# A change to a kernel

A Trainium2 kernel in Tile. Each change is traced through the code before it is run; then its result is given, and at the end why.

## The inputs

From the reference program:

~~~python
D_MODEL = 1024
BATCH = 1
SEQ = 256
DEPTH = 2
GRID_W = 64
CTX_LEN = 256
N_BRANCH = 3
BRANCH_WIDTH = D_MODEL // 2
RET_HEADS = 4
RET_HEAD_DIM = BRANCH_WIDTH // RET_HEADS
RET_WIDTH = RET_HEADS * RET_HEAD_DIM
RET_CHUNK = 128
LRU_WIDTH = BRANCH_WIDTH
LRU_BLOCKS = 8
LRU_BLOCK = LRU_WIDTH // LRU_BLOCKS
LRU_CONV = 4
LRU_CONV_PAD_LEFT = 1
LRU_C = 8.0
ATT_HEAD_DIM = 64
ATT_Q_HEADS = BRANCH_WIDTH // ATT_HEAD_DIM
ATT_KV_HEADS = 2
ATT_GROUP = ATT_Q_HEADS // ATT_KV_HEADS
ATT_WIDTH = ATT_Q_HEADS * ATT_HEAD_DIM
ATT_KV_WIDTH = ATT_KV_HEADS * ATT_HEAD_DIM
Q_BLOCK = 128
ROPE_THETA = 10000.0
D_FF = 256 * ((8 * D_MODEL // 3 + 255) // 256)
MACARON_WEIGHT = 0.5
N_SUB = 3
NORM_EPS = 1e-6
IN_SIZES = (RET_WIDTH, RET_WIDTH, RET_WIDTH, RET_WIDTH, LRU_WIDTH, LRU_WIDTH,
            ATT_WIDTH, ATT_KV_WIDTH, ATT_KV_WIDTH, N_BRANCH * D_MODEL)
D_IN = sum(IN_SIZES)
kernel_name = 'hybrid_retention_rglru_gqa_prefix_dit'
~~~

The reference program's inputs, by name, type and shape:

~~~text
x: float32 [1, 256, 1024]
c: float32 [1, 1024]
ctx: float32 [1, 256, 1024]
c_ctx: float32 [1024]
w_mod: float32 [2, 1024, 9216]
b_mod: float32 [2, 9216]
norm_g: float32 [2, 3, 1024]
ffn_w_in: float32 [2, 2, 1024, 5632]
ffn_w_out: float32 [2, 2, 2816, 1024]
w_in: float32 [2, 1024, 6912]
ret_decay_logit: float32 [2, 2, 4]
ret_norm_g: float32 [2, 512]
lru_conv_w: float32 [2, 4, 512]
lru_conv_b: float32 [2, 512]
lru_w_a: float32 [2, 2, 8, 64, 64]
lru_b_a: float32 [2, 2, 512]
lru_w_x: float32 [2, 2, 8, 64, 64]
lru_b_x: float32 [2, 2, 512]
lru_lambda: float32 [2, 2, 512]
attn_q_norm_g: float32 [2, 64]
attn_k_norm_g: float32 [2, 64]
w_branch: float32 [2, 3, 512, 1024]
w_out: float32 [2, 1024, 1024]
final_norm_g: float32 [1024]
~~~

## The kernel

This version passes the check below. Parts that the changes do not touch are left out, as marked.

~~~python
import math
from contextlib import ExitStack
import concourse.bass as bass
import concourse.tile as tile
from concourse import mybir
from concourse._compat import with_exitstack
F32 = mybir.dt.float32
F32R = mybir.dt.float32r
I32 = mybir.dt.int32
AF = mybir.ActivationFunctionType
ALU = mybir.AluOpType
AX = mybir.AxisListType
PSUM = bass.MemoryType.PSUM
P = 128
D = 1024
KD = D // P
SEQ = 256
CTX = 256
TOK = SEQ + CTX
DEPTH = 2
D_FF = 2816
KF = D_FF // P
RW = 512
EPS = 1e-6
C_RQ, C_RK, C_RV, C_RG = 0, 512, 1024, 1536
C_LX, C_LZ, C_AQ, C_AK, C_GT = 2048, 2560, 3072, 3584, 3840
K_SCALE = float(128 ** -0.5)
A_SCALE = 0.125
GELU_C = 0.044715
GELU_K = math.sqrt(2.0 / math.pi)
DW = 384
SW = 224
MA, MB = 4, 13
NA, NB = 2, 4
LAG = 3
TH = 72
JS, NF = 10, 2
RL, RM, RA = (0.8, 0.8), (0.8, 0.8), (1.33, 2.4)
_PLAIN = ["ret_decay_logit", "ret_norm_g", "attn_q_norm_g", "attn_k_norm_g", "final_norm_g"]
class Cols:
    def __init__(self, t, lo):
        self.t, self.lo = t, lo
    def __getitem__(self, key):
        c = key[-1]
        return self.t[(*key[:-1], slice(c.start - self.lo, (TOK if c.stop is None else c.stop) - self.lo))]
class Net:
    def __init__(self, ctx, tc, a, out):
        self.tc, self.nc, self.a, self.out = tc, tc.nc, a, out
        self.hold = []
        pool = lambda name, **k: ctx.enter_context(tc.tile_pool(name=name, bufs=1, **k))
        self.cp = pool("const")
        self.xp = pool("resid")
        self.wp = pool("weights")
        self.bp = pool("big")
        self.tp = pool("temps")
        self.sp = pool("small")
        self.ps = pool("psum", space=PSUM)
    def big(self, name, dt=F32, shape=None):
        return self.bp.tile(shape or [P, 4, 512], dt, tag="b8", name=name, bufs=11)
    def pair(self, name, lo, dt=F32):
        if lo:
            t = self.big(name, dt, [P, 2, 4, TOK - lo])
            return [Cols(t[:, i], lo) for i in range(2)]
        return [self.big(f"{name}{i}", dt) for i in range(2)]
    def tmp(self, name, shape=None, dt=F32):
        return self.tp.tile(shape or [P, 512], dt, tag="t2", name=name, bufs=9)
    def tiny(self, name, shape, dt=F32):
        return self.sp.tile(shape, dt, tag="ti", name=name, bufs=18)
    def mm_ps(self, name, shape=None):
        return self.ps.tile(shape or [P, 512], F32, tag="mm", name=name, bufs=4)
    def mx_ps(self, name, shape=None):
        return self.ps.tile(shape or [P, 512], F32, tag="mx", name=name, bufs=3)
    def sm_ps(self, name, shape=None):
        return self.ps.tile(shape or [P, 512], F32, tag="sm", name=name, bufs=1)
    def after_hold(self):
        es = ExitStack()
        for ins in self.hold:
            es.enter_context(self.tc.issue_after(ins))
        return es
    def wload(self, src, k0, nk, early=False):
        nc = self.nc
        n = src.shape[2]
        raw = self.wp.tile([P, 1024], F32, tag="raw", name="raw", bufs=4)
        if early:
            whl = self.big("whl", F32R, [P, 2, 1024])
            wh, wl = whl[:, 0], whl[:, 1]
        else:
            wh = self.wp.tile([P, 1024], F32R, tag="wh", name="wh", bufs=3)
            wl = self.wp.tile([P, 1024], F32R, tag="wl", name="wl", bufs=3)
        nc.sync.dma_start(raw[:, :nk * n], src[:, k0:k0 + nk].rearrange("p k n -> p (k n)"))
        with self.after_hold():
            nc.scalar.copy(wh[:, :nk * n], raw[:, :nk * n])
            nc.vector.tensor_tensor(wl[:, :nk * n], raw[:, :nk * n],
                                    wh[:, :nk * n].bitcast(F32), op=ALU.subtract)
        v = lambda t: t[:, :nk * n].rearrange("p (k n) -> p k n", k=nk)
        return v(wh), v(wl)
    def ffn_in(self, l, f, c):
        return self.a["ffn_in"][l, f, c]
    def gate_w(self, l, n, d):
        return self.a["w_in128"][l, 8 + n * KD + d]
    def mm3(self, out, ah, al, bh, bl, first, last):
        mm = self.nc.tensor.matmul
        mm(out, lhsT=ah, rhs=bh, start=first, stop=False)
        mm(out, lhsT=ah, rhs=bl, start=False, stop=False)
        mm(out, lhsT=al, rhs=bh, start=False, stop=last)
    def split(self, hi, lo, src):
        self.nc.scalar.copy(hi, src)
        self.nc.vector.tensor_tensor(lo, src, hi.bitcast(F32), op=ALU.subtract)
# ... lines 109 to 124 left out
    def softplus(self, out, v, n):
        nc = self.nc
        ts, tt, stt = nc.vector.tensor_scalar, nc.vector.tensor_tensor, nc.vector.scalar_tensor_tensor
        mk = lambda nm, dt=F32: self.sp.tile([P, n], dt, tag="spt", name=nm, bufs=10)
# ... lines 129 to 156 left out
    def constants(self):
        nc, a, cp = self.nc, self.a, self.cp
        cst = cp.tile([P, P + SW + DW], F32, name="cst")
        nc.scalar.dma_start(cst[:, 0:P + SW], a["k_const"][:, 0:P + SW])
        self.ident, self.sel, self.dist = cst[:, 0:P], cst[:, P:P + SW], cst[:, P + SW:]
        self.ones = cp.tile([P, P], F32, name="ones")
        nc.vector.memset(self.ones, 1.0)
        self.tiny_b = cp.tile([P, 1], F32, name="tiny_b")
        nc.vector.memset(self.tiny_b, 2.0 ** -100)
    def cond(self):
        nc, a = self.nc, self.a
        c = self.cp.tile([P, 16], F32, name="cc")
        nc.sync.dma_start(c, a["cc"])
        th = self.tiny("cth", [P, 16])
        nc.scalar.activation(th, c, AF.Tanh, scale=0.5)
        nc.vector.scalar_tensor_tensor(th, th, 1.0, c, op0=ALU.add, op1=ALU.mult)
        self.s_col = self.cp.tile([P, 2, KD], F32, name="s_col")
        nc.vector.tensor_scalar(self.s_col, th.rearrange("p (v k) -> p v k", v=2), 0.5, None, op0=ALU.mult)
        self.s_mod = self.cp.tile([P, KD, 32], F32, name="s_mod")
        nc.vector.memset(self.s_mod, 0.0)
        nc.vector.tensor_copy(self.s_mod[:, :, 0:2], self.s_col.rearrange("p v k -> p k v"))
    def load_x(self):
        nc, a = self.nc, self.a
        self.x = [self.xp.tile([P, TOK], F32, tag=f"x{d}", name=f"x{d}") for d in range(KD)]
        st = {}
        def load(d):
            nc.sync.dma_start(self.x[d], a["xT"][d])
        return st, load, lambda d: self.sumsq(d, st, 0, TOK)
    def mod_params(self, l, dma):
        t = self.cp.tile([P, 96], F32, tag="modp", name="modp", bufs=2)
        dma(t, self.a["modp"][l])
        return t[:, 0:72], t[:, 72:96]
    def layer_params(self, l):
# ... lines 190 to 193 left out
        t2 = cp.tile([P, 44], F32, tag="lrup", name="lrup", bufs=2)
        dma(t2, a["lrup"][l])
        self.lru_p = t2
        hb = cp.tile([P, 16], F32, tag="lruh", name="lruh", bufs=2)
        nc.vector.tensor_scalar(hb, t2[:, 20:36], 0.5, None, op0=ALU.mult)
        self.lru_hb = hb
        v = cp.tile([P, 16], F32, tag="spv", name="spv", bufs=2)
        z = cp.tile([P, 8], F32, tag="spz", name="spz", bufs=2)
# ... lines 202 to 204 left out
        spo = cp.tile([P, 16], F32, tag="spo", name="spo", bufs=2)
        self.softplus(spo, v, 16)
        f = cp.tile([P, 36], F32, tag="spf", name="spf", bufs=2)
# ... lines 208 to 211 left out
        g = cp.tile([P, 128], F32, tag="qkg", name="qkg", bufs=1)
# ... lines 213 to 217 left out
        tb = cp.tile([P, 2, 2, 2, 64], F32, tag="attb", name="attb", bufs=1)
# ... lines 219 to 228 left out
    def mod_out(self, part, s, q, n, src, bmod, ng, coef):
        nc = self.nc
        c = s * 24 + part * 8 + q
        bias = bmod[:, c:c + n].unsqueeze(2).broadcast_to([P, n, 2])
        o = self.cp.tile([P, n, 2], F32, tag=f"mod{part}{n}", name="mod_o", bufs=4 if n == 2 else 3)
        nc.vector.tensor_tensor(o, src, bias, op=ALU.add)
        if part == 1:
            g = ng[:, s * 8 + q:s * 8 + q + n].unsqueeze(2).broadcast_to([P, n, 2])
            nc.vector.scalar_tensor_tensor(o, o, 1.0, g, op0=ALU.add, op1=ALU.mult)
        elif part == 2:
            nc.vector.tensor_scalar(o, o, coef, None, op0=ALU.mult)
        return o
    def mod_first(self, part, i):
        nc = self.nc
        pr = self.mx_ps("modrow", [P, 256])
        w = self.a["w_mod256"][part * 4 + i]
        step = 2 if part else (4 if i == 1 else 8)
        for q in range(4):
            if 2 * q % step == 0:
                raw = (self.big("mraw", F32, [P, 8, 256]) if step == 8 else
                       self.wp.tile([P, 4, 256], F32, tag="raw", name="mraw", bufs=4) if step == 4 else
                       self.xp.tile([P, 2, 256], F32, tag=f"h{'hl'[q % 2]}{2 * i + q // 2}", name="mraw"))
                nc.sync.dma_start(raw, w[:, 2 * q:2 * q + step])
            for k in range(2):
                g = 2 * (q % 2) + k
                nc.tensor.matmul(pr[32 * g:32 * g + 32, :], lhsT=self.s_mod[:, 2 * q + k, :], rhs=raw[:, 2 * q % step + k],
                                 start=q < 2, stop=q >= 2, tile_position=(0, 32 * g))
        return pr
    def mod_first_out(self, part, i, pr, bmod, ng, tab):
        nc = self.nc
        row = self.tmp("mrow", [P, 256])
        nc.scalar.copy(row, pr)
        pt = self.sm_ps("modt", [P, 2, 4, 32])
        for j in range(2):
            nc.tensor.transpose(pt[:, j].rearrange("p g c -> p (g c)"), row[:, j * P:(j + 1) * P], self.ident)
        m = self.tiny("modm", [P, 2, 2])
        nc.vector.tensor_reduce(m, pt[:, :, :, 0:2].rearrange("p j g v -> p j v g"), AX.X, ALU.add)
        o = self.mod_out(part, 0, 2 * i, 2, m, bmod, ng, 1.0)
        for j in range(2):
            tab["BA"[part]][2 * i + j] = o[:, j]
        return o
    def start(self, bm, ng, tab):
        nc = self.nc
        mm = nc.tensor.matmul
        with self.tc.manual_schedule(engines={e.engine for e in (nc.tensor, nc.sync)}):
            st, load, square = self.load_x()
            prs, xa, ws = {}, [], []
            bs = self.cp.tile([P, KD, 4], F32R, name="bs")
            hold = []
            def products(part, i):
                prs[part, i] = self.mod_first(part, i)
            def scale(i):
                self.mod_first_out(1, i, prs[1, i], bm, ng, tab)
                t = self.big("xa", F32R, [P, 2, 2, TOK])
                xa.extend([t[:, 0], t[:, 1]])
                for d in (2 * i, 2 * i + 1):
                    for c, v in self.halves(0):
                        A, x = tab["A"][d][:, v:v + 1], self.x[d][:, c:c + 256]
                        hi, lo = (xa[d][:, e, c:c + 256] for e in range(2))
                        nc.scalar.activation(hi, x, AF.Copy, scale=A)
                        nc.vector.scalar_tensor_tensor(lo, x, A, hi.bitcast(F32), op0=ALU.mult, op1=ALU.subtract)
            def shift(i):
                for c, v in self.halves(0):
                    for d in (2 * i, 2 * i + 1):
                        hold[:] = self.modulate(d, r[:, c:c + 256], tab, c, v)
            def weights(i):
                ws.append(self.wload(self.a["ffn_first"], 2 * i, 2, early=True))
            def blocks(i, js):
                for j in js:
                    for k in range(2):
                        w = [t[:, k, j * P:(j + 1) * P] for t in ws[i]]
                        x = xa[2 * i + k]
                        self.mm3(ps[j], w[0], w[1], x[:, 0], x[:, 1], i + k == 0, i + k == 4)
            def fifth(i):
                for k in (2 * i, 2 * i + 1):
                    self.mm3(pb, wb[0][:, k], wb[1][:, k], self.hh[k], self.hl[k], k == 0, k == KD - 1)
            def table(i):
                o = self.mod_first_out(0, i, prs[0, i], bm, ng, tab)
                k = slice(2 * i, 2 * i + 2)
                self.split(bs[:, k, 0:2], bs[:, k, 2:4], o)
            warm = self.tmp("warm")
            nc.vector.memset(warm, 0.0)
            def busy(n):
                pw = self.mx_ps("warm")
                for _ in range(n):
                    mm(pw, lhsT=warm[:, 0:P].bitcast(F32R), rhs=warm.bitcast(F32R), start=True, stop=True)
            busy(10)
            products(1, 0)
            load(0)
            load(1)
            weights(0)
            scale(0)
            busy(8)
            ps = [self.mm_ps("pa") for _ in range(4)]
            for i in range(1, 4):
                blocks(i - 1, (0,))
                products(1, i)
                load(2 * i)
                load(2 * i + 1)
                weights(i)
                blocks(i - 1, (1, 2))
                for d in (2 * i - 2, 2 * i - 1):
                    square(d)
                scale(i)
                if i == 3:
                    self.h_tiles()
                    products(0, 0)
                blocks(i - 1, (3,))
            for d in (6, 7):
                square(d)
            blocks(3, (0,))
            products(0, 1)
            ms = self.token_ms(st, 0, 4)
            blocks(3, (1,))
            products(0, 2)
            wb = self.wload(self.ffn_in(0, 0, KF), 0, KD)
            table(0)
            r = self.tmp("rs")
            nc.scalar.copy(r, self.rstd_bcast(ms))
            table(1)
            products(0, 3)
            blocks(3, (2,))
            shift(0)
            table(2)
            shift(1)
            blocks(3, (3,))
            table(3)
            pb = self.mx_ps("pb")
            shift(2)
            shift(3)
            fifth(0)
            fifth(1)
            fifth(2)
            pt = self.mx_ps("beta", [4, 512])
            for k in range(KD):
                for e in range(2):
                    mm(pt, lhsT=bs[:, k], rhs=ws[k // 2][e][:, k % 2], start=k + e == 0, stop=k + e == KD)
            row = self.tmp("brow", [4, 512])
            nc.scalar.copy(row, pt)
            fifth(3)
            pt = self.sm_ps("betat", [P, 4, 2, 2])
            for j in range(4):
                nc.tensor.transpose(pt[:, j].rearrange("p e v -> p (e v)"), row[:, j * P:(j + 1) * P],
                                    self.ident[0:4, 0:4])
        beta = self.tiny("beta", [P, 4, 2])
        nc.vector.tensor_reduce(beta, pt.rearrange("p j e v -> p j v e"), AX.X, ALU.add)
        ths = []
        for j in range(4):
            th = self.tmp("th")
            nc.vector.tensor_tensor(th, ps[j], r, op=ALU.mult)
            for c, v in self.halves(0):
                nc.scalar.activation(th[:, c:c + 256], th[:, c:c + 256], AF.Silu, bias=beta[:, j, v:v + 1])
            ths.append(th)
        self.hold = hold
        return ths, pb
    def mod(self, l, s, coef, bmod, ng, parts=(0, 1, 2), tab=None):
        tab = tab or {n: [None] * KD for n in "ABG"}
        b0, nb = 2 * parts[0], 2 * len(parts)
        box = {}
        def step(b, j):
            nc = self.nc
            if not box:
                box["S"] = self.cp.tile([P, 2, 96], F32, tag="modS", name="modS", bufs=1)
            if j == 0:
                box["acc"] = [self.tmp(f"macc{v}") for v in range(2)]
            raw = self.wp.tile([P, 2, 512], F32, tag="raw", name="mraw", bufs=4)
            nc.sync.dma_start(raw, self.a["w_mod512"][l, s * 6 + b, :, 2 * j:2 * j + 2])
            for k in range(2):
                for v in range(2):
                    sc, acc = self.s_col[:, v, 2 * j + k:2 * j + k + 1], box["acc"][v]
                    if j + k == 0:
                        nc.vector.tensor_scalar(acc, raw[:, k], sc, None, op0=ALU.mult)
                    else:
                        nc.vector.scalar_tensor_tensor(acc, raw[:, k], sc, acc, op0=ALU.mult, op1=ALU.add)
            if j < 3:
                return
            for v in range(2):
                t = self.tmp("mtr")
                nc.vector.transpose(t, box["acc"][v])
                nc.vector.tensor_reduce(box["S"][:, v, 16 * (b - b0):16 * (b - b0) + 16],
                                        t.rearrange("p (b i) -> p b i", i=32), AX.X, ALU.add)
            if b < b0 + nb - 1:
                return
            n = 4 * nb
            mp = self.sm_ps("modp", [P, 2, n])
            S = box["S"][:, :, 0:16 * nb].rearrange("p v (t m) -> p v t m", m=4)
            for m in range(4):
                nc.tensor.matmul(mp, lhsT=self.sel[:, 96 - 32 * m:224 - 32 * m], rhs=S[:, :, :, m],
                                 start=m == 0, stop=m == 3)
            for i, part in enumerate(parts):
                o = self.mod_out(part, s, 0, 8, mp[:, :, 8 * i:8 * i + 8].rearrange("p v t -> p t v"), bmod, ng, coef)
                for d in range(KD):
                    tab["BAG"[part]][d] = o[:, d]
                tab["BAG"[part] + "t"] = o
        return tab, [lambda b=b, j=j: step(b, j) for b in range(b0, b0 + nb) for j in range(4)]
    def pump(self, n=1):
        with self.after_hold():
            for _ in range(min(n, len(self.bg))):
                self.bg.pop(0)()
    def drain(self, tab):
        while self.bg and not all(all(t is not None for t in tab[n]) for n in "ABG"):
            self.pump()
    def halves(self, lo):
        return [(c, 1 - i) for i, c in enumerate((0, CTX)) if c >= lo]
    def sumsq(self, d, st, c0, c1):
        nc = self.nc
        sq = st["sq"][d] if d in st.setdefault("sq", {}) else self.tmp("sq")
        st["sq"][d] = sq
        if d == 0:
            st["acc"] = sq
        nc.scalar.activation(sq[:, c0:c1], self.x[d][:, c0:c1], AF.Square)
        if 0 < d < KD - 1:
            nc.vector.tensor_tensor(st["acc"][:, c0:c1], st["acc"][:, c0:c1], sq[:, c0:c1], op=ALU.add)
        if d == KD - 1:
            st["last"] = sq
    def update(self, d, ps, tab, c0, c1, st, nlo):
        G = tab["G"][d]
        for c, v in self.halves(0):
            if c0 <= c < c1:
                self.nc.vector.scalar_tensor_tensor(
                    self.x[d][:, c:c + 256], ps[:, c:c + 256], G[:, v:v + 1], self.x[d][:, c:c + 256],
                    op0=ALU.mult, op1=ALU.add)
        if st is not None:
            self.sumsq(d, st, max(c0, nlo), c1)
    def rstd_bcast(self, v):
        nc = self.nc
        n = v.shape[1]
        y = self.rsqrt(v, [P, n])
        dg = self.tmp("dg", [P, n, P])
        for t in range(n):
            nc.vector.tensor_scalar(dg[:, t], self.ident, y[:, t:t + 1], None, op0=ALU.mult)
        r = self.mx_ps("rb", [P, n * P])
        mm = nc.tensor.matmul(r, lhsT=self.ones, rhs=dg.rearrange("p t n -> p (t n)"), start=True, stop=True)
        self.last_pe = mm.ins
        return r
    def token_ms(self, st, c, nt=2):
        nc = self.nc
        sp = self.sm_ps("ssq", [P, nt])
        for t in range(nt):
            for n in ("acc", "last"):
                mm = nc.tensor.matmul(sp[:, t:t + 1], lhsT=st[n][:, c + t * P:c + (t + 1) * P],
                                      rhs=self.ones[:, 0:1], start=n == "acc", stop=n == "last")
        self.last_pe = mm.ins
        v = self.tiny("rv", [P, nt])
        nc.vector.tensor_scalar(v, sp, 1.0 / D, EPS, op0=ALU.mult, op1=ALU.add)
        return v
    def h_tiles(self):
        self.hh = [self.xp.tile([P, TOK], F32R, tag=f"hh{d}", name=f"hh{d}") for d in range(KD)]
        self.hl = [self.xp.tile([P, TOK], F32R, tag=f"hl{d}", name=f"hl{d}") for d in range(KD)]
    def modulate(self, d, r, tab, c, v):
        nc = self.nc
        sl = slice(c, c + 256)
        A, B = (tab[n][d][:, v:v + 1] for n in "AB")
        h1, h2 = self.hh[d][:, sl], self.hl[d][:, sl]
        if d % 2 == 0:
            self.hn = self.tmp("hn", [P, 2, 256])
        t = self.hn[:, d % 2]
        nc.vector.scalar_tensor_tensor(t, self.x[d][:, sl], A, r, op0=ALU.mult, op1=ALU.mult)
        i1 = nc.scalar.activation(h1, t, AF.Identity, bias=B)
        i2 = nc.vector.scalar_tensor_tensor(h2, t, B, h1.bitcast(F32), op0=ALU.add, op1=ALU.subtract)
        return [i1.ins, i2.ins]
    def finish(self, tiles, tab, lo, st, nxt):
        nlo = nxt["lo"] if nxt else CTX
        if nxt:
            self.drain(nxt["tab"])
            self.h_tiles()
        ps = {d: self.mm_ps("pl") for d, _ in tiles}
        marks = []
        for c, v in self.halves(lo):
            n = 0
            for d, mms in tiles:
                for mm in mms(ps[d], c, c + 256):
                    with ExitStack() as es:
                        for at, ins in marks:
                            if n >= at:
                                es.enter_context(self.tc.issue_after(ins))
                        mm()
                    n += 1
                self.update(d, ps[d], tab, c, c + 256, st, nlo)
# ... lines 508 to 513 left out
    def ahead_tiles(self, nxt):
        self.drain(nxt["tab"])
        self.xs = []
        for i in range(0, 2 * KD, 6):
            n = min(6, 2 * KD - i)
            t = self.big("xs", F32R, [P, n, TOK - CTX + 2])
            self.xs += [t[:, k] for k in range(n)]
            self.split(t[:, 0::2, 0:2], t[:, 1::2, 0:2], nxt["tab"]["Bt"][:, i // 2:(i + n) // 2])
    def scale_ahead(self, d, nxt):
        A = nxt["tab"]["A"][d][:, 0:1]
        hi, lo = (self.xs[2 * d + i][:, 2:] for i in range(2))
        x = self.x[d][:, CTX:]
        self.nc.scalar.activation(hi, x, AF.Copy, scale=A)
        self.nc.vector.scalar_tensor_tensor(lo, x, A, hi.bitcast(F32), op0=ALU.mult, op1=ALU.subtract)
    def finish_ahead(self, tiles, tab, lo, st, nxt):
        nc = self.nc
        self.h_tiles()
        with self.tc.manual_schedule(engines={nc.tensor.engine}):
# ... lines 532 to 537 left out
            pss = [self.mm_ps(name) for _, name in self.pre]
            def blocks(ks):
                for k in ks:
                    for ((wh, wl), _), ps in zip(self.pre, pss):
                        self.mm3(ps[:, CTX - 2:], wh[:, k], wl[:, k], self.xs[2 * k], self.xs[2 * k + 1],
                                 k == 0, k == KD - 1)
# ... lines 544 to 554 left out
    def preload(self, items):
        self.pre = [(self.wload(src, 0, KD, early=True), name) for src, name in items]
    def proj_first(self, lo):
        pss = [self.mm_ps(name) for _, name in self.pre]
        mm = self.nc.tensor.matmul
        for sl in [slice(c, c + 256) for c, _ in self.halves(lo)]:
            for i in range(2):
                for ((wh, wl), _), ps in zip(self.pre, pss):
                    for k in range(KD):
                        if i:
                            mm(ps[:, sl], lhsT=wh[:, k], rhs=self.hl[k][:, sl], start=False, stop=k == KD - 1)
                            continue
                        for w in (wh, wl):
                            mm(ps[:, sl], lhsT=w[:, k], rhs=self.hh[k][:, sl], start=k == 0 and w is wh, stop=False)
        return pss
    def proj(self, src, lo, name, bank=None):
        wh, wl = self.wload(src, 0, KD)
        ps = (bank or self.mm_ps)(name)
        for k in range(KD):
            self.mm3(ps[:, lo:], wh[:, k], wl[:, k], self.hh[k][:, lo:], self.hl[k][:, lo:], k == 0, k == KD - 1)
        return ps
    def proj_tok(self, src, ts, name):
        n = src.shape[2]
        nk = 1024 // n
        ps = {t: self.mm_ps(name, [P, n]) for t in ts}
        mm = self.nc.tensor.matmul
        for k0 in range(0, KD, nk):
            wh, wl = self.wload(src, k0, nk)
            for k in range(nk):
                kk = k0 + k
                for t in ts:
                    sl = slice(t * P, (t + 1) * P)
                    mm(ps[t], lhsT=self.hh[kk][:, sl], rhs=wh[:, k], start=kk == 0, stop=False)
                    mm(ps[t], lhsT=self.hh[kk][:, sl], rhs=wl[:, k], start=False, stop=False)
                    mm(ps[t], lhsT=self.hl[kk][:, sl], rhs=wh[:, k], start=False, stop=kk == KD - 1)
        return ps
    def ffn_items(self, l, f):
        return [(self.ffn_in(l, f, o + j), "p" + "ab"[o > 0]) for j in range(2) for o in (0, KF)]
    def hidden(self, l, f, j, lo, first, out):
        nc = self.nc
        pa, pb, th = first.get(j, (None, None, None))
        bank = self.mx_ps if j == 2 and not first else None
        if th is None:
            if pa is None:
                pa = self.proj(self.ffn_in(l, f, j), lo, "pa", bank)
            th = self.tmp("th")
            nc.scalar.activation(th[:, lo:], pa[:, lo:], AF.Silu)
        if pb is None:
            pb = self.proj(self.ffn_in(l, f, KF + j), lo, "pb", bank)
        nc.vector.tensor_tensor(th[:, lo:], th[:, lo:], pb[:, lo:], op=ALU.mult)
        self.split(out[:, 0], out[:, 1], th[:, lo:])
        if j >= 2:
            self.pump(2 if len(self.bg) > TH or j % 8 == 5 else 1)
    def ffn(self, l, f, tab, lo, st, nxt, first=None):
        wout = self.a["ffn_out"][2 * l + f]
        for j0, j1 in ((0, JS), (JS, KF)):
            gs = {}
            if first is None:
                pss = self.proj_first(lo)
                first = {j: (pss[2 * j], pss[2 * j + 1], None) for j in range(2)}
            for j in range(j0, j1):
                if j % 2 == 0:
                    gt = self.big("g", F32R, [P, 2, 2, 512])
                gs[j] = gt[:, j % 2]
                self.hidden(l, f, j, lo, first, gs[j][:, :, lo:])
            self.drain(tab)
            nk = (j1 - j0) // 2
            ends = []
            for d in range(KD):
                ws = [(k0, self.wload(wout[d], k0, nk, j0 > 0 and d == KD - 1 and k0 > j0))
                      for k0 in (j0, j0 + nk)]
                def mms(ps, c0, c1, ws=ws):
                    for k0, (wh, wl) in ws:
                        for k in range(nk):
                            g = gs[k0 + k]
                            yield lambda: self.mm3(ps[:, c0:c1], wh[:, k], wl[:, k], g[:, 0, c0:c1], g[:, 1, c0:c1],
                                                   k0 + k == j0, k0 + k == j1 - 1)
                if j0 and d >= KD - NF:
                    ends.append((d, mms))
                    continue
                ps = self.mm_ps("po")
                for mm in mms(ps, lo, TOK):
                    mm()
                self.update(d, ps, tab, lo, TOK, st if j0 else None, nxt["lo"])
                self.pump()
                if d == 4 and j0:
                    self.preload(nxt["items"])
        self.finish(ends, tab, lo, st, nxt)
    def ffn_last(self, l, f, tab):
# ... lines 644 to 646 left out
        gs = []
        for j in range(KF):
            if j % 4 == 0:
                gt = self.big("g", F32R, [P, 4, 2, 256])
            gs.append(gt[:, j % 4])
            if j >= 2:
                self.hidden(l, f, j, CTX, {}, gs[j])
                continue
            ab = self.tmp("ab", [P, 2, 256])
            th = self.tmp("th", [P, 256])
            beta = self.tiny("beta", [P, 2])
            for i in range(2):
# ... lines 659 to 683 left out
        def mms(t, h, k0, w):
            for k in range(k0, k0 + 2):
                g = gs[k][:, :, t * P:t * P + P]
                self.mm3(po[t, h], g[:, 0], g[:, 1], w[0][:, k - k0], w[1][:, k - k0], k == 0, k == KF - 1)
        def rows(k0, h, early=False):
            return self.wload(self.a["ffn_out_last"][h], k0, 2, early)
        for k0 in range(0, KF - 4, 2):
# ... lines 691 to 718 left out
    def lru_gates_w(self, l, d):
        nc, a = self.nc, self.a
        raw = self.wp.tile([P, 2, 4, P], F32, tag="raw", name="bdr", bufs=4)
        nc.gpsimd.dma_start(raw, a["lru_w"][l, d])
        return raw
    def lru_gates_split(self, raw):
        bd = self.big("bd", F32R, [P, 2, 2, 4, P])
        with self.after_hold():
            self.split(bd[:, 0], bd[:, 1], raw)
        return bd[:, 0], bd[:, 1]
# ... lines 729 to 731 left out
        raws = [self.lru_gates_w(l, d) for d in range(2)]
# ... lines 733 to 803 left out
    def att_prep(self, l, lo, out):
# ... lines 805 to 823 left out
        pt = self.mx_ps("ktp", [P, 4, P])
# ... lines 825 to 827 left out
        pt = pt.rearrange("p t d -> p (t d)")
        kk = self.big("kk", F32R)
        KH, KL = [kk[:, 0], kk[:, 1]], [kk[:, 2], kk[:, 3]]
# ... lines 831 to 837 left out
        QS = self.pair("QS", lo, F32R)
# ... lines 839 to 873 left out
        rq8 = self.sp.tile([P, 32], F32, tag="rq8", name="rq8", bufs=1)
# ... lines 875 to 881 left out
        prs, PT = {}, {}
# ... lines 883 to 897 left out
        def turn(t, m, g):
            nk = 2 if t < 2 else 4
            pr = prs.pop((t, m, g))
            if m == 0:
                PT[t, g] = self.big(f"PT{g}", F32, [P, 4, 4, P])
            pt = self.mx_ps("ptp", [P, 4, P])
            for k in range(nk):
                nc.tensor.transpose(pt[:, k], pr[:, k * P:(k + 1) * P], self.ident)
            nc.scalar.copy(PT[t, g][:, :nk, m], pt[:, :nk])
        def values(t, m, g):
            if m < 3 or g == 0:
                return
            nk = 2 if t < 2 else 4
            po = self.mx_ps("apv", [P, 4, P])
            pts = [PT.pop((t, i)) for i in range(2)]
            for k in range(nk):
                for i in range(2):
                    nc.tensor.matmul(po[64 * i:64 * i + 64], lhsT=v[:, k, 64 * i:64 * i + 64], rhs=pts[i][:, k],
                                     start=k == 0, stop=k == nk - 1, tile_position=(0, 64 * i))
            sl = slice(t * P, (t + 1) * P)
            self.split(QS[0][:, :, sl], QS[1][:, :, sl], po)
# ... lines 919 to 929 left out
        for dst, w, t0, scale in ((kT, 1, 0, K_SCALE), (qT, 0, lo // P, 1.0), (v, 2, 0, None)):
# ... lines 931 to 1009 left out
    def gates(self, l, n, lo, out, every=KD):
        out[:] = self.pair("gth", lo)
        for d in range(KD):
            wh, wl = self.wload(self.gate_w(l, n, d), 0, KD)
            pg = self.mm_ps("gt")
            for k in range(KD):
                self.mm3(pg[:, lo:], wh[:, k], wl[:, k], self.hh[k][:, lo:], self.hl[k][:, lo:], k == 0, k == KD - 1)
                if (k + 1) % every == 0 and k < KD - 1:
                    yield
            self.nc.scalar.activation(out[d // 4][:, d % 4, lo:], pg[:, lo:], AF.Tanh, scale=0.5)
            yield
    def merge(self, l, n, y, lo, m32, mo=None, ths=None, every=4):
        nc, a = self.nc, self.a
        stt, tt = nc.vector.scalar_tensor_tensor, nc.vector.tensor_tensor
        yh, yl = y
        first = not m32
# ... lines 1026 to 1049 left out
    def weave(self, main, side, ratio):
        due = 0.0
        for _ in main:
            due += ratio
            while due >= 1:
                due -= 1
                next(side, None)
        for _ in side:
            pass
    def mixer(self, l, tab, lo, st, nxt):
        nc, a = self.nc, self.a
        y_lru, y_ret, qkv, att, m32 = [], [], [], [], []
        def lead(*gens):
            for g in gens:
                yield from g()
        lru = self.lru(l, lo, y_lru)
        for _ in range(4):
            next(lru)
        ths = [[] for _ in range(3)]
        gates = lambda n, every=KD: lambda: self.gates(l, n, lo, ths[n], every)
        self.weave(lru, lead(lambda: self.ret_proj(l, lo, qkv), gates(1)), RL[l])
        self.weave(lead(lambda: self.merge(l, 1, y_lru, lo, m32, ths=ths[1]), gates(0)),
                   lead(lambda: self.retention(l, lo, qkv, y_ret), lambda: self.att_prep(l, lo, att)), RM[l])
        with self.tc.manual_schedule(engines={nc.tensor.engine}):
            self.weave(self.attention(att, lo),
                       lead(lambda: self.merge(l, 0, y_ret, lo, m32, ths=ths[0], every=2), gates(2, 2)),
                       RA[l])
        if lo:
            self.preload(nxt["items"])
        mo = [self.pair(f"m{p}", lo, F32R) for p in "hl"]
        for _ in self.merge(l, 2, att[0], lo, m32, mo, ths[2]):
            pass
        ws = []
        if lo:
            self.ahead_tiles(nxt)
        for d in range(KD):
            w = self.wload(a["w_out"][l, d], 0, KD)
            def mms(ps, c0, c1, w=w):
                for k in range(KD):
                    yield lambda: self.mm3(ps[:, c0:c1], w[0][:, k], w[1][:, k], mo[0][k // 4][:, k % 4, c0:c1],
                                           mo[1][k // 4][:, k % 4, c0:c1], k == 0, k == KD - 1)
            if d >= KD - 2:
                ws.append((d, mms))
                continue
            ps = self.mm_ps("wo")
            for mm in mms(ps, lo, TOK):
                mm()
            self.update(d, ps, tab, lo, TOK, st, nxt["lo"])
            if lo:
                self.scale_ahead(d, nxt)
            if d == 3 and not lo:
                self.preload(nxt["items"])
        (self.finish_ahead if lo else self.finish)(ws, tab, lo, st, nxt)
    def run(self):
        nc = self.nc
        self.constants()
        self.cond()
        bm, ng = self.mod_params(0, nc.scalar.dma_start)
        tab = {n: [None] * KD for n in "ABG"}
        ths, pb = self.start(bm, ng, tab)
        first = {j: (None, None if j else pb, th) for j, th in enumerate(ths)}
        self.bg = self.mod(0, 0, 0.5, bm, ng, (2,), tab)[1]
        tabs = [[tab, None, None], [None] * 3]
        for l in range(DEPTH):
            for s in range(3):
                if l + s == 0:
                    continue
                if s == 0:
                    bm, ng = self.mod_params(l, nc.gpsimd.dma_start)
                tabs[l][s], steps = self.mod(l, s, 0.5, bm, ng)
                self.bg += steps
        for l in range(DEPTH):
# ... lines 1122 to 1125 left out
            lx = [(self.a["w_in128"][l, ct], "lx") for ct in range(4)]
            self.ffn(l, 0, tabs[l][0], 0, {}, dict(tab=tabs[l][1], lo=0, items=lx), None if l else first)
            self.mixer(l, tabs[l][1], lo, {}, dict(tab=tabs[l][2], lo=lo, items=self.ffn_items(l, 1)))
            if last:
# ... lines 1130 to 1133 left out
def tile_backbone(ctx: ExitStack, tc: tile.TileContext, a: dict, out: bass.AP):
    Net(ctx, tc, a, out).run()
# ... lines 1136 to 1140 left out
    def rope(hd):
        half = hd // 2
        freqs = (10000.0 ** (-np.arange(0, half, 2, dtype=np.float64) / half)).astype(f32)
        ang = [rows[:, None] * freqs[None], cols[:, None] * freqs[None]]
        c = np.concatenate([np.concatenate([np.cos(g), np.cos(g)], 1) for g in ang], 1)
        s = np.concatenate([np.concatenate([-np.sin(g), np.sin(g)], 1) for g in ang], 1)
        return np.stack([np.stack([t[:128], t[128:]], 1) for t in (c, s)], 1).astype(f32)
# ... lines 1148 to 1151 left out
def _packed(inputs):
    import numpy as np
    a = {n: np.asarray(v) for n, v in inputs.items()}
    def tiles(w, n):
        k, m = w.shape[-2:]
        w = w.reshape(*w.shape[:-2], k // P, P, m // n, n)
        i = w.ndim - 4
        return w.transpose(*range(i), i + 2, i + 1, i, i + 3)
    def cols(v):
        return np.swapaxes(v.reshape(*v.shape[:-1], -1, P), -1, -2)
    o = {}
    o["xT"] = np.concatenate([a["ctx"][0], a["x"][0]]).T.reshape(KD, P, TOK)
    o["cc"] = np.concatenate([cols(a["c"][0]), cols(a["c_ctx"])], 1)
    o["modp"] = np.concatenate([cols(a["b_mod"])] + [cols(a["norm_g"][:, s]) for s in range(3)], 2)
    o["lrup"] = np.concatenate([cols(a["lru_conv_w"][:, j]) for j in range(4)] + [cols(a["lru_conv_b"])]
                               + [cols(a[n][:, d]) for n in ("lru_b_a", "lru_b_x", "lru_lambda") for d in range(2)], 2)
    g = np.zeros((DEPTH, 2, P, 2, 4, P), np.float32)
    for i, n in enumerate(("lru_w_a", "lru_w_x")):
        for e in range(2):
            s = slice(64 * e, 64 * e + 64)
            g[:, :, s, i, :, s] = a[n][:, :, e::2].transpose(0, 1, 3, 2, 4)
    o["lru_w"] = g
    o["w_mod256"] = tiles(a["w_mod"][0, :, 0:2 * D], 256)
    o["w_mod512"] = tiles(a["w_mod"], 512)
    o["ffn_first"] = tiles(a["ffn_w_in"][0, 0, :, 0:512], 512)[0]
    o["ffn_in"] = tiles(a["ffn_w_in"], P)
    w = a["ffn_w_out"].reshape(2 * DEPTH, D_FF, D)
    o["ffn_out"] = tiles(w[:-1], P)
    o["ffn_out_last"] = tiles(w[-1], 512)
    w = a["w_in"]
    o["w_in512"] = tiles(np.concatenate([w[:, :, C_RQ:C_LX], w[:, :, C_AQ:C_AK]], 2), 512)
    o["w_in256"] = tiles(w[:, :, C_AK:C_GT], 256)[:, 0]
    o["w_in128"] = tiles(np.concatenate([w[:, :, C_LX:C_AQ], w[:, :, C_GT:]], 2), P)
    b = a["w_branch"]
    att = b[:, 2].reshape(DEPTH, 2, 4, 64, KD, P).transpose(0, 4, 1, 3, 2, 5).reshape(DEPTH, 1, KD, P, 4, P)
    o["w_branch"] = np.concatenate([tiles(b[:, :2], P), att], 1)
    o["w_out"] = tiles(a["w_out"], P)
    return o
def kernel(**inputs):
# ... lines 1191 to 1199 left out
    for name, v in data.items():
        v = _np.ascontiguousarray(v)
        arrays[f"in_{name}_dram"] = v
        aps[name] = nc.dram_tensor(f"in_{name}_dram", v.shape, mybir.dt.from_np(v.dtype), kind="ExternalInput").ap()
    out = nc.dram_tensor("out_0_dram", (1, SEQ, D), F32, kind="ExternalOutput").ap()
    with _tile.TileContext(nc, schedule_with_timeline_sim=True) as tc:
        tile_backbone(tc, aps, out)
    res = _run(nc, [arrays], core_ids=[0])
    return _np.asarray(res.results[0]["out_0_dram"])
~~~

## The check

Each version is built for the chip and then run in the instruction-level simulator with its race detector on. The run must end, and the outputs must be finite and agree with the reference within bounds. A version can fail by a data race, a semaphore race, a deadlock, NaN or inf, wrong values, a read of memory that it has not written, or a refusal by the build. The simulator fills memory that was never written with NaN and refuses most reads of bytes that still belong to an earlier tile. Tile gives a tile its slot at its first write; tiles of one tag take their slots in the order in which the code first writes them, while other ready work may be reordered; a deadlock over slots is found when the kernel is built. The race detector takes semaphore waits and drains, with what follows from them, as order. Queue order serves between TensorE's matmuls and transposes, except in the row-tile case below; on another engine it does not order a compute instruction's write after an earlier compute instruction's read, whatever the distance. It also counts as data races, when nothing orders them, two engines on one PSUM bank and 32-partition quadrant, reads included; two matmuls from different row tiles of one tiling mode into one bank and quadrant; and two Pool instructions in which different Q7 cores both read or both write the same 16 partitions, the cores being counted from each operand's start partition. A wait on an engine's compute instruction covers its earlier compute instructions. Most reads of SBUF or PSUM bytes last written under another tensor's name are refused, padding included.

## Change 1, to the kernel above

~~~diff
--- before.py
+++ after.py
@@ -242,22 +242,24 @@
         nc = self.nc
         pr = self.mx_ps("modrow", [P, 256])
         w = self.a["w_mod256"][part * 4 + i]
-        step = 2 if part else (4 if i == 1 else 8)
+        if part:
+            t = self.xp.tile([P, 8, 256], F32, tag=f"h{'hl'[i // 2]}{i % 2}", name="mraw")
+            raws = [t[:, 0:4], t[:, 4:8]]
+        else:
+            raws = [self.wp.tile([P, 4, 256], F32, tag="raw", name="mraw", bufs=4) for _ in range(2)]
+        for h, raw in enumerate(raws):
+            nc.sync.dma_start(raw, w[:, 4 * h:4 * h + 4])
         for q in range(4):
-            if 2 * q % step == 0:
-                raw = (self.big("mraw", F32, [P, 8, 256]) if step == 8 else
-                       self.wp.tile([P, 4, 256], F32, tag="raw", name="mraw", bufs=4) if step == 4 else
-                       self.xp.tile([P, 2, 256], F32, tag=f"h{'hl'[q % 2]}{2 * i + q // 2}", name="mraw"))
-                nc.sync.dma_start(raw, w[:, 2 * q:2 * q + step])
             for k in range(2):
                 g = 2 * (q % 2) + k
-                nc.tensor.matmul(pr[32 * g:32 * g + 32, :], lhsT=self.s_mod[:, 2 * q + k, :], rhs=raw[:, 2 * q % step + k],
+                nc.tensor.matmul(pr[32 * g:32 * g + 32, :], lhsT=self.s_mod[:, 2 * q + k, :],
+                                 rhs=raws[q // 2][:, 2 * (q % 2) + k],
                                  start=q < 2, stop=q >= 2, tile_position=(0, 32 * g))
-        return pr
-    def mod_first_out(self, part, i, pr, bmod, ng, tab):
-        nc = self.nc
         row = self.tmp("mrow", [P, 256])
         nc.scalar.copy(row, pr)
+        return row
+    def mod_first_out(self, part, i, row, bmod, ng, tab):
+        nc = self.nc
         pt = self.sm_ps("modt", [P, 2, 4, 32])
         for j in range(2):
             nc.tensor.transpose(pt[:, j].rearrange("p g c -> p (g c)"), row[:, j * P:(j + 1) * P], self.ident)
@@ -272,7 +274,7 @@
         mm = nc.tensor.matmul
         with self.tc.manual_schedule(engines={e.engine for e in (nc.tensor, nc.sync)}):
             st, load, square = self.load_x()
-            prs, xa, ws = {}, [], []
+            prs, xa, wa, wb = {}, [], [], []
             bs = self.cp.tile([P, KD, 4], F32R, name="bs")
             hold = []
             def products(part, i):
@@ -287,100 +289,141 @@
                         hi, lo = (xa[d][:, e, c:c + 256] for e in range(2))
                         nc.scalar.activation(hi, x, AF.Copy, scale=A)
                         nc.vector.scalar_tensor_tensor(lo, x, A, hi.bitcast(F32), op0=ALU.mult, op1=ALU.subtract)
+            def fetch(i):
+                load(2 * i)
+                load(2 * i + 1)
+                wa.append(self.wload(self.a["ffn_first"], 2 * i, 2, early=True))
+            def fetch_b(h):
+                wb.append(self.wload(self.a["ffn_firstb"], 4 * h, 4, early=True))
+            def blocks(i, js):
+                for j in js:
+                    for k in range(2):
+                        if j < 4:
+                            w = [t[:, k, j * P:(j + 1) * P] for t in wa[i]]
+                        else:
+                            w = [t[:, 2 * (i % 2) + k, (j - 4) * P:(j - 3) * P] for t in wb[i // 2]]
+                        x = xa[2 * i + k]
+                        self.mm3(ps[j], w[0], w[1], x[:, 0], x[:, 1], i + k == 0, i + k == 4)
+            def table(i):
+                o = self.mod_first_out(0, i, prs[0, i], bm, ng, tab)
+                k = slice(2 * i, 2 * i + 2)
+                self.split(bs[:, k, 0:2], bs[:, k, 2:4], o)
             def shift(i):
                 for c, v in self.halves(0):
                     for d in (2 * i, 2 * i + 1):
                         hold[:] = self.modulate(d, r[:, c:c + 256], tab, c, v)
-            def weights(i):
-                ws.append(self.wload(self.a["ffn_first"], 2 * i, 2, early=True))
-            def blocks(i, js):
-                for j in js:
-                    for k in range(2):
-                        w = [t[:, k, j * P:(j + 1) * P] for t in ws[i]]
-                        x = xa[2 * i + k]
-                        self.mm3(ps[j], w[0], w[1], x[:, 0], x[:, 1], i + k == 0, i + k == 4)
+            def normed(j):
+                th = self.tmp("th")
+                nc.vector.tensor_tensor(th, ps[j], r, op=ALU.mult)
+                ths.append(th)
             def fifth(i):
                 for k in (2 * i, 2 * i + 1):
-                    self.mm3(pb, wb[0][:, k], wb[1][:, k], self.hh[k], self.hl[k], k == 0, k == KD - 1)
-            def table(i):
-                o = self.mod_first_out(0, i, prs[0, i], bm, ng, tab)
-                k = slice(2 * i, 2 * i + 2)
-                self.split(bs[:, k, 0:2], bs[:, k, 2:4], o)
+                    self.mm3(pb, wc[0][:, k], wc[1][:, k], self.hh[k], self.hl[k], k == 0, k == KD - 1)
+            def betas(w, n):
+                pt = self.sm_ps("beta", [4, n])
+                kk = 1024 // n
+                for k in range(KD):
+                    for e in range(2):
+                        mm(pt, lhsT=bs[:, k], rhs=w[k // kk][e][:, k % kk], start=k + e == 0, stop=k + e == KD)
+                row = self.tmp("brow", [4, n])
+                nc.scalar.copy(row, pt)
+                return row
+            def beta_out(row, n):
+                t = n // P
+                pt = self.sm_ps("betat", [P, t, 2, 2])
+                for j in range(t):
+                    nc.tensor.transpose(pt[:, j].rearrange("p e v -> p (e v)"), row[:, j * P:(j + 1) * P],
+                                        self.ident[0:4, 0:4])
+                beta = self.tiny("beta", [P, t, 2])
+                nc.vector.tensor_reduce(beta, pt.rearrange("p j e v -> p j v e"), AX.X, ALU.add)
+                return beta
             warm = self.tmp("warm")
             nc.vector.memset(warm, 0.0)
             def busy(n):
-                pw = self.mx_ps("warm")
+                pw = self.mm_ps("warm")
                 for _ in range(n):
                     mm(pw, lhsT=warm[:, 0:P].bitcast(F32R), rhs=warm.bitcast(F32R), start=True, stop=True)
             busy(10)
             products(1, 0)
-            load(0)
-            load(1)
-            weights(0)
+            fetch(0)
             scale(0)
-            busy(8)
-            ps = [self.mm_ps("pa") for _ in range(4)]
-            for i in range(1, 4):
-                blocks(i - 1, (0,))
-                products(1, i)
-                load(2 * i)
-                load(2 * i + 1)
-                weights(i)
-                blocks(i - 1, (1, 2))
-                for d in (2 * i - 2, 2 * i - 1):
-                    square(d)
-                scale(i)
-                if i == 3:
-                    self.h_tiles()
-                    products(0, 0)
-                blocks(i - 1, (3,))
-            for d in (6, 7):
+            products(1, 1)
+            fetch(1)
+            fetch_b(0)
+            busy(4)
+            ps = [self.mm_ps("pa") for _ in range(4)] + [self.mx_ps("pb") for _ in range(2)]
+            ths = []
+            blocks(0, (0, 1))
+            scale(1)
+            products(1, 2)
+            fetch(2)
+            blocks(0, (2, 3))
+            for d in range(4):
                 square(d)
-            blocks(3, (0,))
+            blocks(1, (0, 1))
+            scale(2)
+            products(1, 3)
+            fetch(3)
+            fetch_b(1)
+            blocks(1, (2, 3))
+            blocks(0, (4,))
+            for d in range(4, 6):
+                square(d)
+            scale(3)
+            products(0, 0)
+            self.h_tiles()
+            blocks(0, (5,))
+            blocks(1, (4,))
+            for d in range(6, 8):
+                square(d)
+            blocks(1, (5,))
             products(0, 1)
+            blocks(2, (0, 1))
             ms = self.token_ms(st, 0, 4)
-            blocks(3, (1,))
+            blocks(2, (2,))
+            table(0)
             products(0, 2)
-            wb = self.wload(self.ffn_in(0, 0, KF), 0, KD)
-            table(0)
+            blocks(2, (3, 4))
             r = self.tmp("rs")
             nc.scalar.copy(r, self.rstd_bcast(ms))
             table(1)
             products(0, 3)
-            blocks(3, (2,))
+            wc = self.wload(self.ffn_in(0, 0, KF + 2), 0, KD)
+            blocks(2, (5,))
             shift(0)
+            blocks(3, (0,))
+            normed(0)
             table(2)
             shift(1)
+            blocks(3, (1,))
+            normed(1)
+            table(3)
+            blocks(3, (2,))
+            normed(2)
+            shift(2)
             blocks(3, (3,))
-            table(3)
-            pb = self.mx_ps("pb")
-            shift(2)
+            normed(3)
             shift(3)
-            fifth(0)
-            fifth(1)
-            fifth(2)
-            pt = self.mx_ps("beta", [4, 512])
-            for k in range(KD):
-                for e in range(2):
-                    mm(pt, lhsT=bs[:, k], rhs=ws[k // 2][e][:, k % 2], start=k + e == 0, stop=k + e == KD)
-            row = self.tmp("brow", [4, 512])
-            nc.scalar.copy(row, pt)
-            fifth(3)
-            pt = self.sm_ps("betat", [P, 4, 2, 2])
-            for j in range(4):
-                nc.tensor.transpose(pt[:, j].rearrange("p e v -> p (e v)"), row[:, j * P:(j + 1) * P],
-                                    self.ident[0:4, 0:4])
-        beta = self.tiny("beta", [P, 4, 2])
-        nc.vector.tensor_reduce(beta, pt.rearrange("p j e v -> p j v e"), AX.X, ALU.add)
-        ths = []
+            ra = betas(wa, 512)
+            blocks(3, (4,))
+            pb = self.mm_ps("pb")
+            ba = beta_out(ra, 512)
+            rb = betas(wb, 256)
+            blocks(3, (5,))
+            bb = beta_out(rb, 256)
+            for i in range(4):
+                fifth(i)
         for j in range(4):
-            th = self.tmp("th")
-            nc.vector.tensor_tensor(th, ps[j], r, op=ALU.mult)
             for c, v in self.halves(0):
-                nc.scalar.activation(th[:, c:c + 256], th[:, c:c + 256], AF.Silu, bias=beta[:, j, v:v + 1])
-            ths.append(th)
+                nc.scalar.activation(ths[j][:, c:c + 256], ths[j][:, c:c + 256], AF.Silu, bias=ba[:, j, v:v + 1])
+        for j in range(2):
+            u = self.tmp("u")
+            nc.vector.tensor_tensor(u, ps[4 + j], r, op=ALU.mult)
+            for c, v in self.halves(0):
+                nc.vector.scalar_tensor_tensor(ths[j][:, c:c + 256], u[:, c:c + 256], bb[:, j, v:v + 1],
+                                               ths[j][:, c:c + 256], op0=ALU.add, op1=ALU.mult)
         self.hold = hold
-        return ths, pb
+        return {0: (None, 1, ths[0]), 1: (None, 1, ths[1]), 2: (None, pb, ths[2]), 3: (None, None, ths[3])}
     def mod(self, l, s, coef, bmod, ng, parts=(0, 1, 2), tab=None):
         tab = tab or {n: [None] * KD for n in "ABG"}
         b0, nb = 2 * parts[0], 2 * len(parts)
@@ -473,8 +516,11 @@
         nc.vector.tensor_scalar(v, sp, 1.0 / D, EPS, op0=ALU.mult, op1=ALU.add)
         return v
     def h_tiles(self):
-        self.hh = [self.xp.tile([P, TOK], F32R, tag=f"hh{d}", name=f"hh{d}") for d in range(KD)]
-        self.hl = [self.xp.tile([P, TOK], F32R, tag=f"hl{d}", name=f"hl{d}") for d in range(KD)]
+        self.hh, self.hl = [], []
+        for p, h in (("h", self.hh), ("l", self.hl)):
+            for i in range(2):
+                t = self.xp.tile([P, 4, TOK], F32R, tag=f"h{p}{i}", name=f"h{p}{i}")
+                h += [t[:, k] for k in range(4)]
     def modulate(self, d, r, tab, c, v):
         nc = self.nc
         sl = slice(c, c + 256)
@@ -601,7 +647,8 @@
             nc.scalar.activation(th[:, lo:], pa[:, lo:], AF.Silu)
         if pb is None:
             pb = self.proj(self.ffn_in(l, f, KF + j), lo, "pb", bank)
-        nc.vector.tensor_tensor(th[:, lo:], th[:, lo:], pb[:, lo:], op=ALU.mult)
+        if pb != 1:
+            nc.vector.tensor_tensor(th[:, lo:], th[:, lo:], pb[:, lo:], op=ALU.mult)
         self.split(out[:, 0], out[:, 1], th[:, lo:])
         if j >= 2:
             self.pump(2 if len(self.bg) > TH or j % 8 == 5 else 1)
@@ -1106,8 +1153,7 @@
         self.cond()
         bm, ng = self.mod_params(0, nc.scalar.dma_start)
         tab = {n: [None] * KD for n in "ABG"}
-        ths, pb = self.start(bm, ng, tab)
-        first = {j: (None, None if j else pb, th) for j, th in enumerate(ths)}
+        first = self.start(bm, ng, tab)
         self.bg = self.mod(0, 0, 0.5, bm, ng, (2,), tab)[1]
         tabs = [[tab, None, None], [None] * 3]
         for l in range(DEPTH):
@@ -1174,6 +1220,7 @@
     o["w_mod256"] = tiles(a["w_mod"][0, :, 0:2 * D], 256)
     o["w_mod512"] = tiles(a["w_mod"], 512)
     o["ffn_first"] = tiles(a["ffn_w_in"][0, 0, :, 0:512], 512)[0]
+    o["ffn_firstb"] = tiles(a["ffn_w_in"][0, 0, :, D_FF:D_FF + 256], 256)[0]
     o["ffn_in"] = tiles(a["ffn_w_in"], P)
     w = a["ffn_w_out"].reshape(2 * DEPTH, D_FF, D)
     o["ffn_out"] = tiles(w[:-1], P)
~~~

### Trace

1. The diff, hunk by hunk.
 - `mod_first`: weights for part 1 go into one `xp` tile per i, tags hh0, hh1, hl0, hl1, [P,8,256]. Weights for part 0 go into two `raw` tiles. The copy to `mrow` (tag t2) moves here, and the function returns `row`.
 - `mod_first_out`: takes `row`.
 - `start`: reordered. `fetch_b` and `wb` hold a second weight block, `ps` has six tiles (4 mm, 2 mx), `betas` and `beta_out` go through the sm bank, `pb` and `warm` use mm, and `wc` is column block KF+2. `normed` makes `th` inside the block, and a dict is returned.
 - `h_tiles`: four tiles [P,4,TOK] instead of sixteen.
 - `hidden`: skips the product when `pb` is 1.
 - `run`: `first` comes from `start`.
 - `_packed`: adds `ffn_firstb`.

2. Indices in `mod_first`. The load is `w[:, 4 * h:4 * h + 4]`, and the read is `raws[q // 2][:, 2 * (q % 2) + k]`. For q=0,k=0 this is raws[0] slice 0, w slice 0. For q=2,k=1 it is raws[1] slice 1, w slice 5, and `s_mod[:, 5]` matches. For q=3,k=1 it is slice 3 of the second half, w slice 7. The groups g=0..3 each start at q<2 and stop at q>=2 in their own quadrant, all on row tile 0.

3. Do the h tags agree in size and name? Part 1 gives hh0, hh1, hl0, hl1 at 8·256·4 = 8192 bytes; `f"h{p}{i}"` gives the same four names at 4·512·4 = 8192 bytes. The total is 32 KiB, the same as sixteen tags of 2 KiB. The first write of the new tiles is in `shift(0)`, after the matmuls that read `mraw`; those come earlier in the PE's code order. `h += [...]` extends the same list objects as `self.hh` and `self.hl`, so each gets eight views, and `t[:, k]` is [P,512], as `modulate` and `fifth` index it.

4. Does the coarser release of h block later code? A new hh0 now waits for the readers of all four old d. In `finish`, old h is read by projections that the code issues before the new tiles are made, and none of those depends on the new tiles. Part of `finish` and `finish_ahead` is left out; the printed lines show no reader of old h that needs a new one.

5. The `raw` tag, four slots of 4 KiB. Code order is fetch0, fetch1, b0, fetch2, fetch3, b1, then two each for products(0,0) to (0,3), then wc. Fetch3 needs fetch0's raw, which is freed by the ACT copy and the DVE subtract into a `whl`. Products(0,2) needs earlier raws freed; the last of those are read by the matmuls of products(0,0), which stand earlier on the PE. SP is held in code order, and each load waits only on work ahead of it.

6. The `b8` tag, eleven slots. In order: whl0, xa0, whl1, whlb0, xa1, whl2, xa2, whl3, whlb1, xa3. That is ten held together at worst, so nothing waits. `mraw` no longer uses this tag. `whl` is [P,2,1024], and nk·n = 4·256 = 1024 fits exactly.

7. PSUM. `warm` takes mm slots twice, without readers, before `ps[0..3]` fill the four. In mx the first writes are modrow10 to 13, ps[4] at `blocks(0, (4,))`, modrow00, ps[5] at `blocks(0, (5,))`, modrow01, modrow02, rb, modrow03. Once ps[4] and ps[5] hold two banks, can the third circulate? Each modrow is now freed by the copy inside `mod_first`, and rb by `nc.scalar.copy(r, ...)`. Had the copy stayed in `mod_first_out`, modrow01 would hold the bank until `table(1)`, behind modrow02 in PE order; the moved copy removes that cycle. `pb = self.mm_ps("pb")` is first written in `fifth(0)`, and ps[0] is read by `normed(0)` well before.

8. The single sm bank, in PE order: modt for (1,0) to (1,3), ssq, modt for (0,0) to (0,3), beta(512), betat, beta(256), betat. Beta(512) is freed by the copy to `ra`, and its betat by a reduce to `ba`; `betas(wb)` comes after that. No two are interleaved.

9. The t2 tag, nine slots, in code order: warm, m10, m11, m12, sq0–3, m13, sq4, sq5, m00, sq6, sq7, m01, m02, dg, r, m03, hn pairs and th. The first nine fit outright. Sq4 can take warm's slot, as its last reader is `busy(4)`; sq5 can take m10's. Near m02 the live ones are sq0, sq7 and m00 to m02. Around `normed(1)` they are r, th0, th1, m03 and hn tiles, and at the end r, four th, two brow and two u, nine in the worst case. Is any writer behind a later tile's reader? m12 precedes sq0, but its copy waits only for products(1,2), which needs no square. m03 precedes hn, and products(0,3) is ahead of `shift(0)`. No cycle appears.

10. The accumulations. `blocks` starts at i+k=0 and stops at i+k=4, which only i=3,k=1 reaches. Counting calls: j=0,1 get i=0,1,2,3; j=2 gets (0),(1),(2),(3); j=3 gets i=2 through `(3, 4)`; j=4 likewise; j=5 gets 0,1,2,3. Every `blocks(i)` follows `scale(i)` and `fetch(i)`. For j=4,5 and i=2, `wb[1]` was fetched after products(1,3), slice 2·(i%2)+k = 0 or 1, k-tile 4 or 5. For i=3 it is slices 2 and 3, k-tiles 6 and 7, matching `xa[6]`, `xa[7]`.

11. `betas`: n=512 gives kk=2 and `wa[k // 2]`; n=256 gives kk=4 and `wb[k // 4]`. Start only at k=e=0, stop only at k=7,e=1. `bs` is complete after `table(3)`, ahead of `betas(wa)`. `beta_out` transposes [4,128] blocks and sums over e, the hi and lo columns.

12. Values. `ffn_firstb` takes columns D_FF to D_FF+256, shape [P,8,256], the gate halves for j=0,1. KF+2 in `ffn_in` is columns D_FF+256 on, the gate for j=2, returned as `2: (None, pb, ths[2])`. For j=3 `pb` is None and `hidden` projects it. For j=0,1 the tail computes `(u + bb) * ths` with u = ps·r, after Silu with `ba`; `hidden` then skips the multiply. A PSUM tile compared with 1 by `pb != 1` takes the ordinary unequal result, so j=2 multiplies.

13. Operands of the new instructions. `normed` and `u` read one PSUM input and `r`, copied to SBUF. The final `scalar_tensor_tensor` has SBUF tensors starting at partition 0, with a [P,1] scalar. ps[4] and ps[5] are read after their last matmuls, by a tracked dependency.

14. `hold` ends as the last `modulate` of `shift(3)`, which relies only on `table(3)`, r and x, so work queued after it cannot be something it waits for. The loading loop of `kernel` is printed and takes every packed name; how `data` is made is left out.

15. Weighing. No step leaves a fault. The riskiest new access is the mx bank shared by the last modrows and rb while ps[4] and ps[5] stay open; it is closed by `nc.scalar.copy(row, pr)` inside `mod_first`. The coarser h tiles come next, closed by step 4 as far as printed lines go. The version is expected to build, run and agree with the reference.

Verdict before the run: it passes the check (chance of passing: 85 in 100).

### Result

The version passed the check. It also gave the right result on a Trainium2 chip.

## Why change 1 passed

A near version deadlocked:

~~~text
DeadlockException: Deadlock detected!
Tile raw_525 (needed by I-528, InstDMACopy from kernel.py::90) is waiting for a slot of tag 'raw' (without tag= or offset=, a tile's tag is its name) of pool 'weights' (bufs=4); all of that tag's slots are held by mraw_456, mraw_457, mraw_513, mraw_514.
Tile modrow_455 (needed by I-460, InstMatmult from kernel.py::255) is waiting for a slot of tag 'mx' of pool 'psum' (bufs=3); all of that tag's slots are held by modrow_402, pb_189, pb_190.
If the tiles on a line above must be live at the same time, raise bufs= for their tag or give some of them another tag.
  line 1252, in kernel: with _tile.TileContext(nc, schedule_with_timeline_sim=True) as tc:
~~~

From that version to this one:

~~~diff
--- before.py
+++ after.py
@@ -256,9 +256,9 @@
                                  rhs=raws[q // 2][:, 2 * (q % 2) + k],
                                  start=q < 2, stop=q >= 2, tile_position=(0, 32 * g))
-        return pr
-    def mod_first_out(self, part, i, pr, bmod, ng, tab):
-        nc = self.nc
         row = self.tmp("mrow", [P, 256])
         nc.scalar.copy(row, pr)
+        return row
+    def mod_first_out(self, part, i, row, bmod, ng, tab):
+        nc = self.nc
         pt = self.sm_ps("modt", [P, 2, 4, 32])
         for j in range(2):
~~~

The tightest place is tag `mx`, three banks, once `ps[4]` and `ps[5]` are open. Only one bank then circulates, through modrow(0,1), modrow(0,2), `rb` and modrow(0,3). What keeps it moving is `nc.scalar.copy(row, pr)` inside `mod_first`: the copy that frees a modrow's bank waits only for that bank's own matmuls and for a `t2` slot for `row`, taken in the order in which the code first writes the tiles of `t2`.

The near version, which had that copy in `mod_first_out`, shows what the line prevents. Its message names `modrow_455` waiting while `modrow_402`, `pb_189` and `pb_190` hold all `mx` slots. By allocation order, 402 is products(0,1), 455 is products(0,2), and `raw_525` is `wc`. The copy that would free 402 stood in `table(1)`, written after `products(0, 2)` and after `nc.scalar.copy(r, self.rstd_bcast(ms))`.

The copy is a ScalarE instruction, so PE order alone does not hold it back. The likely link is tag `t2`: its `mrow` is first written after `dg` and `r`; `r` needs `rb`, which needs the bank after 455. That link is inferred; the message prints only the slots.

`raw_525` is a consequence: `mraw_456` and `mraw_457` feed the stuck products(0,2), and `mraw_513` and `mraw_514` feed products(0,3) behind it.

The deciding rule, first writes of one tag in code order, comes from the stated behaviour of Tile; the shortage of slots comes from the message.

The trace in hindsight. The forecast was right, and step 7 decided it: it named the bank, the moved copy and the cycle that the near version shows.

- Step 7's "behind modrow02 in PE order" is false for the copy itself, which is `nc.scalar.copy`; the manual schedule covers only `nc.tensor` and `nc.sync`. The order likely reaches it through `r` and `rb`.
- Step 14's "relies only on table(3), r and x" is false: `modulate` also reads A, which `scale(3)` produces.

Step 4 rested partly on left-out lines of `finish` and `finish_ahead`. Step 9 did not count any `t2` use inside the left-out `rsqrt`. Step 12 guessed how `pb != 1` treats a PSUM tile. The pass settles these for this build.

To carry over. When a change keeps accumulators open in a small PSUM tag, check that each tile circulating in the remaining bank is copied out before the code first writes the next tile of that tag. Follow the copy's destination tag too, since its first-write order can put the release behind the waiter.
